# A change to a kernel

A Trainium2 kernel in Tile for eight cores. Each change is traced through the code before it is run; then its result is given, and at the end why.

## The inputs

From the reference program:

~~~python
D_MODEL = 1024
BATCH = 1
SEQ = 512
DEPTH = 1
ATTN_HEADS = 8
ATTN_HEAD_DIM = 64
ATTN_WIDTH = ATTN_HEADS * ATTN_HEAD_DIM
KV_LATENT = 128
IDX_HEADS = 8
IDX_HEAD_DIM = 64
TOPK_MAX = 256
Q_BLOCK = 128
POOL_WINDOWS = (2, 4, 8, 16)
POOL_GROUP = 128
POOL_WIDTH = len(POOL_WINDOWS) * POOL_GROUP
N_EXPERTS = 32
TOP_K_EXPERTS = 4
D_FF = 1024
SWIGLU_LIMIT = 7.0
SWIGLU_ALPHA = 1.702
MOE_BLOCK = 128
DEEPNORM_ALPHA = (2.0 * DEPTH) ** 0.25
DEEPNORM_BETA = (8.0 * DEPTH) ** -0.25
LN_EPS = 1e-5
N_MOD = 6
IN_SIZES = (ATTN_WIDTH, KV_LATENT, IDX_HEADS * IDX_HEAD_DIM, IDX_HEAD_DIM, IDX_HEADS, POOL_WIDTH, 2 * D_MODEL)
IN_COLS = sum(IN_SIZES)
kernel_name = 'hybrid_dsa_pool_moe_deepnorm_block'
_drawn_inputs = setup_float32
def setup_float32(seed: int = 0) -> dict:
    key = jax.random.key(0)
    ks = jax.random.split(key, 24)
    f32 = jnp.float32
    L, D, E, F, R = DEPTH, D_MODEL, N_EXPERTS, D_FF, KV_LATENT
    nrm = lambda k, shape, s: jax.random.normal(k, shape, f32) * s
    return {
        'x': nrm(ks[0], (BATCH, SEQ, D), 1.0),
        'c': nrm(ks[1], (BATCH, D), 1.0),
        'w_ada': nrm(ks[2], (L, D, N_MOD * D), 0.5 * D ** -0.5),
        'b_ada': nrm(ks[3], (L, N_MOD * D), 0.01),
        'w_in': nrm(ks[4], (L, D, IN_COLS), D ** -0.5),
        'kv_norm_g': 1.0 + nrm(ks[5], (L, R), 0.02),
        'w_uk': nrm(ks[6], (L, R, ATTN_HEADS, ATTN_HEAD_DIM), R ** -0.5),
        'w_uv': nrm(ks[7], (L, R, ATTN_HEADS, ATTN_HEAD_DIM), R ** -0.5),
        'w_pool_group': nrm(ks[8], (L, len(POOL_WINDOWS), POOL_GROUP, POOL_GROUP), POOL_GROUP ** -0.5),
        'pool_scale': 1.0 + nrm(ks[9], (L, POOL_WIDTH), 0.02),
        'w_branch_attn': nrm(ks[10], (L, ATTN_WIDTH, D), ATTN_WIDTH ** -0.5),
        'w_branch_pool': nrm(ks[11], (L, POOL_WIDTH, D), POOL_WIDTH ** -0.5),
        'w_out': nrm(ks[12], (L, D, D), D ** -0.5 * DEEPNORM_BETA),
        'ln1_g': 1.0 + nrm(ks[13], (L, D), 0.02),
        'ln1_b': nrm(ks[14], (L, D), 0.02),
        'w_router': nrm(ks[15], (L, D, E), D ** -0.5),
        'b_router': nrm(ks[16], (L, E), 0.01),
        'w_gate_up': nrm(ks[17], (L, E, D, 2 * F), D ** -0.5),
        'b_gate_up': nrm(ks[18], (L, E, 2 * F), 0.01),
        'w_down': nrm(ks[19], (L, E, F, D), F ** -0.5 * DEEPNORM_BETA),
        'b_down': nrm(ks[20], (L, E, D), 0.01),
        'ln2_g': 1.0 + nrm(ks[21], (L, D), 0.02),
        'ln2_b': nrm(ks[22], (L, D), 0.02),
    }
def setup_float32(seed=0):
    import zlib
    import numpy as np
    out = dict(_drawn_inputs(seed))
    spreads = {}
    factors = {'b_ada': 5.966,
     'kv_norm_g': 34.57,
     'pool_scale': 119.619,
     'b_router': 22.889,
     'b_gate_up': 55.741,
     'b_down': 39.512,
     'ln2_g': 21.023,
     'ln2_b': 21.408}
    for name, (base, spread) in spreads.items():
        noise = np.random.default_rng([zlib.crc32(name.encode()), seed]).standard_normal(out[name].shape)
        drawn = base * np.exp(spread * noise) if base else spread * noise
        out[name] = __import__('jax').numpy.asarray(drawn.astype(out[name].dtype))
    for name, factor in factors.items():
        out[name] = (out[name] * factor).astype(out[name].dtype)
    return out
def setup_inputs():
    return {k: jnp.asarray(v).astype(jnp.bfloat16) for k, v in setup_float32(0).items()}
~~~

## The kernel

This version passes the check below. Parts that the changes do not touch are left out, as marked.

~~~python
# ... lines 1 to 5 stand in the diff
ALU = mybir.AluOpType
ACTF = mybir.ActivationFunctionType
GROUPS = [list(range(8))]
# ... lines 9 to 14 stand in the diff
    return {
        "w_ada": (None, None, A),
        "w_gate_up": (None, A, None, None),
        "b_gate_up": (None, A, None),
        "w_down": (None, A, None, None),
    }
def kernel(tc, ins, outs):
    nc = tc.nc
    V, S, G, T, SP = nc.vector, nc.scalar, nc.gpsimd, nc.tensor, nc.sync
    pid = V.partition_id()
    from contextlib import ExitStack
    es = ExitStack()
    with es:
        P0 = es.enter_context(tc.sbuf_pool(name="p0", bufs=1))
        PS = es.enter_context(tc.psum_pool(name="ps", bufs=8))
        SA = es.enter_context(tc.sbuf_pool(name="sa", bufs=1))
        WT = es.enter_context(tc.sbuf_pool(name="wt", bufs=1))
        def wt(shape, dt, name, off, bufs=1, tag=None):
            return WT.tile(shape, dt, name=name, tag=tag or name, bufs=bufs, offset=int(off * 1024))
        def ps(shape, dt=F32):
            return PS.tile(shape, dt, name="ps", tag="ps")
        def bc(ap, n):
            return ap.unsqueeze(2).broadcast_to([ap.shape[0], ap.shape[1], n])
        wgu = [None] * 4
        wdn = [None] * 4
        es1 = ExitStack()
        ST = es1.enter_context(tc.sbuf_pool(name="st", bufs=1))
        ET = mybir.EngineType
# ... lines 43 to 63 left out
        def load(out, in_, depth=3, after=None):
            d = SP.dma_start(out=out, in_=in_)
            if len(chain) >= depth:
                tc.add_manual_dep(d.ins, chain[-depth].ins.name, sync_dep, reason="bounds the DMA queue ahead of exchanges")
            if after is not None:
                tc.add_manual_dep(d.ins, after.ins.name, sync_dep, reason="keeps the queue free for an exchange")
# ... lines 70 to 74 left out
        with tc.manual_schedule(engines={ET.PE, ET.DVE, ET.Activation, ET.Pool, ET.SP}):
# ... lines 76 to 110 left out
            dum = P0.tile([128, 1], F32, name="dum")
            V.memset(dum[:], 0.0)
            S.activation(dum[:], dum[:], ACTF.Tanh)
            ident = P0.tile([128, 128], BF, name="ident")
# ... lines 115 to 117 left out
            x1cm = tc.collective(replica_groups=GROUPS, shared_outs=[mall[:]], sems=1)
# ... lines 119 to 136 left out
            epst = P0.tile([128, 1], F32, name="epst")
            V.memset(epst[:], EPS)
# ... lines 139 to 141 left out
            qib = ST.tile([128, 4, 2, 128], BF, name="qib")
            V.memset(qib[:], 0.0)
            qb = ST.tile([128, 4, 128], BF, name="qb", tag="qb")
            V.memset(qb[:], 0.0)
            cst = ST.tile([128, 960], BF, name="cst", tag="cst")
            V.memset(cst[:], 0.0)
            xT = ST.tile([128, 8, 528], BF, name="xT", tag="xT")
# ... lines 149 to 156 left out
            mtmp = P0.tile([128, 6, 2], F32, name="mtmp")
            V.tensor_copy(mtmp[:], pmod[:])
            V.tensor_tensor(mown[:], mtmp[:, :, 0], mtmp[:, :, 1], op=ALU.add)
            for b in (0, 64, -64):
# ... lines 161 to 176 stand in the diff
            x1c.wait_inc(x1c.sems[0], 16, acquire=[mall[:]])
            x1cm.__exit__(None, None, None)
            G.tensor_copy(kp[:], kpi[:])
            hm = P0.tile([128, 1], F32, name="hm")
            V.tensor_copy(hm[:], hms[:, bass.ds(pid, 1)])
            nhm = P0.tile([128, 1], F32, name="nhm")
            V.tensor_scalar(nhm[:], hm[:], -1.0, 1.0, op0=ALU.mult, op1=ALU.add)
            rcf = ST.tile([128, 16], F32, name="rcf")
            V.tensor_copy(rcf[:], rci[:])
            rc = ST.tile([128, 4, 64], F32, name="rc")
            rcd = ST.tile([128, 4, 16], F32, name="rcd")
            for g, w in enumerate((2, 4, 8, 16)):
                V.memset(rc[:, g, :], 1.0 / w)
                V.tensor_scalar(rcd[:, g, :], rcf[:], float(w), float(w), op0=ALU.min, op1=ALU.subtract)
# ... lines 191 to 197 stand in the diff
                pt = ps([128, 512], BF)
                for c in range(4):
                    T.transpose(pt[:, 128 * c:128 * c + 128], xr[:, c, 128 * k:128 * k + 128], ident[:])
                if k % 2:
                    V.tensor_copy(xT[:, k, 16:528], pt[:])
                else:
                    S.copy(xT[:, k, 16:528], pt[:])
            pva = ps([128, 48], BF)
            T.transpose(pva[:], vpa[:], ident[0:48, 0:48])
            bada = P0.tile([128, 48], F32, name="bada")
            V.tensor_copy(bada[:], pva[:])
            xo = ST.tile([128, 8, 80], BF, name="xo")
            V.tensor_copy(xo[:], xT[:, :, bass.ds(pid * 64, 80)])
            mod = P0.tile([128, 48], F32, name="mod")
            V.tensor_tensor(mod[:], mall[:].rearrange("p r f -> p (r f)"), bada[:], op=ALU.add)
            sc1 = P0.tile([128, 8], F32, name="sc1")
            V.tensor_scalar(sc1[:], mod[:, 8:16], 1.0, None, op0=ALU.add)
            sh1 = mod[:, 0:8]
            kw32 = SA.tile([128, 8, 64], F32, name="kw32", tag="kw32", offset=38912)
            V.tensor_tensor(kw32[:], wqi[:, :, 512:576], bc(sc1[:], 64), op=ALU.mult)
            kwh = SA.tile([128, 8, 2, 64], BF, name="kwh", tag="kwh", offset=34816)
            kwl = SA.tile([128, 8, 2, 64], BF, name="kwl", tag="kwl", offset=36864)
            for d in range(2):
                S.copy(kwh[:, :, d, :], kw32[:])
# ... lines 222 to 282 left out
            for g in range(4):
# ... lines 284 to 289 left out
                else:
                    rl = ST.tile([128, 512], F32, name="rl", tag="rl", bufs=2)
                    S.activation(rl[:], pd[:], ACTF.Relu)
                    V.scalar_tensor_tensor(acc[:], rl[:], wi[:, g:g + 1], acc[:], op0=ALU.mult, op1=ALU.add)
            psc2 = ps([128, 512])
            T.matmul(psc2[:], ddt[:], acc[:], start=True, stop=True)
            scr = ST.tile([128, 512], F32, name="scr", tag="t5")
            V.tensor_tensor(scr[:], psc2[:], cau[:], op=ALU.add)
        tc.no_sync_barrier()
        hall = P0.tile([128, 4, 1024], BF, name="hall")
        gall = P0.tile([128, 4, 32], BF, name="gall")
        x2cm = tc.collective(replica_groups=GROUPS, shared_outs=[hall[:], gall[:]], sems=2)
        x2c = x2cm.__enter__()
        t1b = tc.manual_schedule(engines={ET.PE, ET.DVE, ET.Activation, ET.Pool})
        t1b.__enter__()
        mx = P0.tile([128, 8], F32, name="mx")
        selb = ST.tile([128, 512], BF, name="selb", tag="t1")
# ... lines 307 to 309 left out
        V.tensor_scalar(selb[:], scr[:], -2.0e38, NEG, op0=ALU.is_gt, op1=ALU.mult)
        pv = ps([128, 40], BF)
        T.transpose(pv[:, 0:NV], vp[0:NV, :], ident[0:NV, 0:NV])
        vT = P0.tile([128, 40], F32, name="vT")
# ... lines 314 to 320 stand in the diff
            for k in range(8):
                xc = xT[:, k, 16 + 128 * c:144 + 128 * c]
                T.matmul(pc[:, c, :], xc, cwh[:, k, :], start=k == 0, stop=False)
                T.matmul(pc[:, c, :], xc, cwl[:, k, :], start=False, stop=False)
            for k in range(8):
                for i in range(2):
                    T.matmul(pc[:, c, :], shb[:, k, i, :], wck[:, k, :], start=False, stop=k == 7 and i == 1)
# ... lines 328 to 331 left out
        csq = ST.tile([128, 4, 128], BF, name="csq", tag="t10")
        ssq = P0.tile([128, 4], F32, name="ssq")
        for c in range(4):
            S.activation(csq[:, c, :], pc[:, c, :], ACTF.Square, accum_out=ssq[:, c:c + 1])
        mhalf = P0.tile([128, 4], F32, name="mhalf")
        G.memset(mhalf[:], -0.5)
        G.tensor_scalar(ssq[:], ssq[:], 1.0 / 128.0, EPS, op0=ALU.mult, op1=ALU.add)
        G.tensor_tensor(ssq[:], ssq[:], mhalf[:], op=ALU.pow)
        u32 = ST.tile([128, 4, 80], F32, name="u32")
        S.copy(u32[:], pu[:])
        puk = ps([128, 512], BF)
        for g in range(4):
            T.transpose(puk[:, 128 * g:128 * g + 128], wuk[:, 128 * g:128 * g + 128], ident[:])
# ... lines 345 to 353 left out
        for hf in range(2):
# ... lines 355 to 389 left out
        for hf in range(2):
# ... lines 391 to 394 left out
            S.activation(gt[:, 8 * hf:8 * hf + 8, :], pg[:], ACTF.Tanh, scale=0.5)
# ... lines 396 to 398 left out
        yp = ST.tile([128, 4, 64], BF, name="yp")
        for g in range(4):
            S.activation(yp[:, g, :], pyp[:, g, :], ACTF.Copy, scale=vcol("pool_scale", 4)[:, g:g + 1])
# ... lines 402 to 405 left out
        mp = ST.tile([128, 8, 64], F32, name="mp", tag="t7")
        bp = ST.tile([128, 8, 64], F32, name="bp", tag="t8")
        S.copy(bp[:], pbp[:])
        G.tensor_tensor(mp[:], gt[:, 8:16, :], bp[:], op=ALU.mult)
        G.tensor_tensor(mp[:], mp[:], bp[:], op=ALU.add)
        sc2 = P0.tile([128, 8], F32, name="sc2")
        G.tensor_scalar(sc2[:], mod[:, 32:40], 1.0, None, op0=ALU.add)
        g1h = P0.tile([128, 8], F32, name="g1h")
        G.tensor_scalar(g1h[:], mod[:, 16:24], 0.5, None, op0=ALU.mult)
        hA = P0.tile([128, 8], F32, name="hA")
        G.tensor_tensor(hA[:], vcol("ln1_g", 8), sc2[:], op=ALU.mult)
# ... lines 417 to 423 stand in the diff
        bT = P0.tile([128, 4, 16], F32, name="bT")
        S.copy(bT[:].rearrange("p a b -> p (a b)"), pbt[:])
        G.tensor_scalar(bT[:, :, 8:16], bT[:, :, 8:16], 1.0, None, op0=ALU.add)
        sm = P0.tile([128, 4], F32, name="sm")
        rs = P0.tile([128, 4], F32, name="rs")
        pp2 = ST.tile([128, 2, 4, 512], BF, name="pp2", tag="xT")
# ... lines 430 to 432 left out
        S.activation(dum[:], epst[:], ACTF.Exp)
        for g in range(4):
            T.matmul(pls[g][:], ident[:], selb[:], start=False, stop=True)
            V.tensor_reduce(mxg[:, g:g + 1], pls[g][:], axis=mybir.AxisListType.X, op=ALU.max, negate=True)
            S.activation(pr[:, g, :], pls[g][:], ACTF.Exp, bias=mxg[:, g:g + 1], accum_out=sm[:, g:g + 1])
        for g in range(4):
            V.reciprocal(rs[:, g:g + 1], sm[:, g:g + 1])
            V.tensor_scalar(pr[:, g, :], pr[:, g, :], rs[:, g:g + 1], None, op0=ALU.mult)
        pps = [ps([128, 512], BF) for c in range(4)]
        for g in range(4):
            for c in range(4):
                T.transpose(pps[c][:, 128 * g:128 * g + 128], pr[:, g, 128 * c:128 * c + 128], ident[:])
        for c in range(4):
            (V.tensor_copy if c % 2 else S.copy)(prT[:, c, :], pps[c][:])
        ol = ST.tile([128, 512], BF, name="ol", tag="t10")
        ya = ST.tile([128, 4, 64], BF, name="ya")
        for hf in range(2):
            cs = slice(256 * hf, 256 * hf + 256)
# ... lines 451 to 453 left out
            if hf:
                S.activation(ol[:, cs], pol[:], ACTF.Copy, scale=vcol("kv_norm_g", 1))
            else:
                V.tensor_scalar(ol[:, cs], pol[:], vcol("kv_norm_g", 1), None, op0=ALU.mult)
        for hf in range(2):
# ... lines 459 to 461 left out
                T.matmul(pya[:, gg, :], wuv[:, 128 * g:128 * g + 128], ol[:, 128 * g:128 * g + 128], start=True, stop=True)
            cp = S.copy if hf else V.tensor_copy
            cp(ya[0:64, 2 * hf:2 * hf + 2, :], pya[0:64, :, 0:64])
# ... lines 465 to 471 stand in the diff
            for j in range(4 * hf, 4 * hf + 4):
                for k in range(4):
                    T.matmul(pba[:, j % 4, :], wba[:, k, 128 * j:128 * j + 128], ya[:, k, :], start=k == 0, stop=k == 3)
            V.scalar_tensor_tensor(ma[:, js, :], gt[:, js, :], 1.0, pba[:], op0=ALU.add, op1=ALU.mult)
            V.tensor_tensor(mix[:, js, :], ma[:, js, :], mp[:, js, :], op=ALU.add)
        es1.close()
        wo = wt([128, 8, 1024], BF, "wo", 0)
        wov = ins["w_out"][0].rearrange("(k p) f -> p k f", p=128)
        for h in range(4):
            load(wo[:, 2 * h:2 * h + 2, :], wov[:, 2 * h:2 * h + 2, :])
        def load_expert(e, a, b, after=None):
            wgu[e], wdn[e] = a, b
            gv = ins["w_gate_up"][0, e].rearrange("(k p) f -> p k f", p=128)
            dv = ins["w_down"][0, e].rearrange("(k p) f -> p k f", p=128)
            for c in (0, 2, 1, 3):
                for h in range(2):
                    load(a[:, 4 * h:4 * h + 4, 512 * c:512 * c + 512], gv[:, 4 * h:4 * h + 4, 512 * c:512 * c + 512], after=after)
                    after = None
            for c in range(2):
                for h in range(2):
                    load(b[:, 4 * h:4 * h + 4, 512 * c:512 * c + 512], dv[:, 4 * h:4 * h + 4, 512 * c:512 * c + 512])
        load_expert(0, SA.tile([128, 8, 2048], BF, name="wguA", tag="wguA", offset=0), SA.tile([128, 8, 1024], BF, name="wdnA", tag="wdnA", offset=32768))
        load_expert(1, wt([128, 8, 2048], BF, "wguC", 35.125), wt([128, 8, 1024], BF, "wdnC", 67.125))
        SB = es.enter_context(tc.sbuf_pool(name="sb", bufs=1, reuse_waits="tile"))
        def layernorm_T(psum_half, gain, base, zz, zs, out):
            pst = ps([128, 128])
            halves = [psum_half(0), psum_half(1)]
            for hf in range(2):
                js = slice(4 * hf, 4 * hf + 4)
                V.tensor_tensor(zz[:, js, :], halves[hf], bc(gain[:, js], 64), op=ALU.mult)
                V.tensor_tensor(zz[:, js, :], zz[:, js, :], base[:, js, :], op=ALU.add)
                S.copy(zs[:, js, 0, :], zz[:, js, :])
                V.tensor_tensor(zs[:, js, 1, :], zz[:, js, :], zz[:, js, :], op=ALU.mult)
                for k in range(4 * hf, 4 * hf + 4):
                    T.matmul(pst[:], onemb[:], zs[:, k].rearrange("p a b -> p (a b)"), start=k == 0, stop=k == 7)
            st = P0.tile([128, 2, 64], F32, name="lnst", bufs=2)
            V.tensor_copy(st[:].rearrange("p a b -> p (a b)"), pst[:])
            vr = P0.tile([128, 64], F32, name="lnvr", bufs=2)
            V.tensor_tensor(vr[:], st[:, 0, :], st[:, 0, :], op=ALU.mult)
            V.tensor_tensor(vr[:], st[:, 1, :], vr[:], op=ALU.subtract)
            V.tensor_scalar(vr[:], vr[:], 0.0, EPS, op0=ALU.max, op1=ALU.add)
            S.activation(vr[:], vr[:], ACTF.Sqrt)
            V.tensor_tensor(out, zz[:], st[:, 0, :].unsqueeze(1).broadcast_to([128, 8, 64]), op=ALU.subtract)
            V.reciprocal(vr[:], vr[:])
            V.tensor_tensor(out, out, vr[:].unsqueeze(1).broadcast_to([128, 8, 64]), op=ALU.mult)
# ... lines 517 to 535 left out
        for hf in range(2):
# ... lines 537 to 552 left out
        V.tensor_scalar(nm1[:], m8[:, 0:1], -1.0, None, op0=ALU.mult)
        V.memset(m8[:, 4:8], 3.0e38)
# ... lines 555 to 557 left out
        S.activation(ex[:], lgt[:], ACTF.Exp, bias=nm1[:])
        V.scalar_tensor_tensor(ex[:], lw[:], -2.0e38, ex[:], op0=ALU.is_lt, op1=ALU.mult)
        sg = P0.tile([64, 1], F32, name="sg")
        V.tensor_reduce(sg[:], ex[:], axis=mybir.AxisListType.X, op=ALU.add)
        V.reciprocal(sg[:], sg[:])
        go = P0.tile([64, 32], BF, name="go")
        V.tensor_scalar(go[:], ex[:], sg[:], None, op0=ALU.mult)
        t1b.__exit__(None, None, None)
        x2c.remote_dma_broadcast_einops(hall[:], h2o[:], remote_sem=x2c.sems[0], repeat="R (c i) d -> S (R i) c d", sizes={"c": 4, "i": 16})
        x2c.remote_dma_broadcast_einops(gall[:], go[:], remote_sem=x2c.sems[1], repeat="R (c i) d -> S (R i) c d", sizes={"c": 4, "i": 16})
        x2c.wait_inc(x2c.sems[1], 16, acquire=[gall[:]])
        x2c.wait_inc(x2c.sems[0], 16, acquire=[hall[:]])
        x2cm.__exit__(None, None, None)
        pgt_ = ps([32, 64], BF)
        T.transpose(pgt_[:], go[:], ident[0:64, 0:64])
        goT = P0.tile([32, 64], BF, name="goT")
        S.copy(goT[:], pgt_[:])
# ... lines 575 to 581 stand in the diff
        G.tensor_tensor(x1[:], nT[:], bc(vcol("ln1_g", 8), 64), op=ALU.mult)
# ... lines 583 to 593 stand in the diff
            T.matmul(ppos[:, d:4, :].rearrange("p a b -> p (a b)"), ones[:], mk[:, 0:4 - d, :].rearrange("p a b -> p (a b)"), start=False, stop=d == 3)
        pos = P0.tile([128, 4, 4], F32, name="pos")
        V.scalar_tensor_tensor(pos[:], ppos[:], 1.0, mk[:], op0=ALU.add, op1=ALU.mult)
# ... lines 597 to 622 stand in the diff
            tag = tag or name
            if tag not in mo_tags:
                n = 1
                for d in shape[1:]:
                    n *= d
                n = n * (2 if dt == BF else 4)
                n = (n + 31) // 32 * 32
                mo_tags[tag] = mo_off[0]
# ... lines 631 to 774 stand in the diff
~~~

## The check

Each version is built for the chip and then run in the instruction-level simulator with its race detector on. The run must end, and the outputs must be finite and agree with the reference within bounds. A version can fail by a data race, a semaphore race, a deadlock, NaN or inf, wrong values, a read of memory that it has not written, or a refusal by the build. The simulator fills memory that was never written with NaN and refuses most reads of bytes that still belong to an earlier tile. Tile gives a tile its slot at its first write; tiles of one tag take their slots in the order in which the code first writes them, while other ready work may be reordered; a deadlock over slots is found when the kernel is built. The race detector takes semaphore waits and drains, with what follows from them, as order. Queue order serves between TensorE's matmuls and transposes, except in the row-tile case below; on another engine it does not order a compute instruction's write after an earlier compute instruction's read, whatever the distance. It also counts as data races, when nothing orders them, two engines on one PSUM bank and 32-partition quadrant, reads included; two matmuls from different row tiles of one tiling mode into one bank and quadrant; and two Pool instructions in which different Q7 cores both read or both write the same 16 partitions, the cores being counted from each operand's start partition. A wait on an engine's compute instruction covers its earlier compute instructions. Most reads of SBUF or PSUM bytes last written under another tensor's name are refused, padding included.

## Change 1, to the kernel above

~~~diff
--- before.py
+++ after.py
@@ -1,5 +1,6 @@
 from concourse import mybir
 import concourse.bass as bass
+from concourse.dve_ops import TENSOR_MUL_SAT
 BF = mybir.dt.bfloat16
 F32 = mybir.dt.float32
 I32 = mybir.dt.int32
@@ -9,6 +10,8 @@
 ALPHA = 2.0 ** 0.25
 EPS = 1e-5
 NEG = -1.0e30
+CAP = 192
+STEP = 208
 REPL = -3.0e38
 def input_shard_spec():
     A = ("core_a", "core_b", "hbm")
@@ -161,16 +164,16 @@
                 G.affine_select(ddt[:], ddt[:], [[-1, 128]], ALU.not_equal, 1.0, base=b, channel_multiplier=1)
             for hf in range(2):
                 G.affine_select(cst[64 * hf:64 * hf + 64, :], cst[64 * hf:64 * hf + 64, :], [[-1, 960]], ALU.is_ge, NEG, base=448, channel_multiplier=1)
-            iot_i = ST.tile([128, 128], I32, name="iot_i", tag="iot_i")
-            G.iota(iot_i[:], [[1, 128]], base=1, channel_multiplier=0)
-            iot = P0.tile([128, 128], F32, name="iot")
+            iot_i = ST.tile([128, CAP], I32, name="iot_i", tag="iot_i")
+            G.iota(iot_i[:], [[1, CAP]], base=1, channel_multiplier=0)
+            iot = P0.tile([128, CAP], F32, name="iot")
             G.tensor_copy(iot[:], iot_i[:])
             G.affine_select(tri[:], tri[:], [[1, 128]], ALU.is_gt, 0.0, base=0, channel_multiplier=-1)
             rci = ST.tile([128, 16], I32, name="rci")
             G.iota(rci[:], [[1, 16]], base=1, channel_multiplier=0)
             x1c.remote_dma_broadcast_einops(mall[:], mown[:], remote_sem=x1c.sems[0], repeat="R p f -> S p R f")
             kpi = ST.tile([33, 512], I32, name="kpi", tag="t3")
-            kp = P0.tile([33, 512], BF, name="kp")
+            kp = ST.tile([33, 512], BF, name="kp")
             G.memset(kpi[:], 0)
             G.iota(kpi[0:1, :], [[256, 2], [0, 256]], base=0, channel_multiplier=0)
             G.iota(kpi[32:33, :], [[0, 2], [1, 256]], base=0, channel_multiplier=0)
@@ -191,7 +194,7 @@
             for g, w in enumerate((2, 4, 8, 16)):
                 V.tensor_scalar(rcd[:, g, :], rcd[:, g, :], nhm[:], float(w), op0=ALU.mult, op1=ALU.add)
             V.reciprocal(rc[:, :, 0:16], rcd[:])
-            al = P0.tile([33, 4, 128], BF, name="al")
+            al = ST.tile([33, 4, 128], BF, name="al")
             for h in range(8):
                 V.memset(al[:, h // 2, (h % 2) * 64:(h % 2) * 64 + 64], 2.0 ** -(h + 1))
             for k in range(8):
@@ -314,7 +317,7 @@
         S.copy(vT[:, 0:NV], pv[:, 0:NV])
         def vcol(nm, n):
             return vT[:, vec[nm]:vec[nm] + n]
-        shb = ST.tile([128, 8, 2, 128], BF, name="shb", tag="t2")
+        shb = SA.tile([128, 8, 2, 128], BF, name="shb", tag="shb", offset=22016)
         G.tensor_copy(shb[:], shl[:].unsqueeze(3).broadcast_to([128, 8, 2, 128]))
         pc = ps([128, 4, 128])
         for c in range(4):
@@ -417,7 +420,7 @@
         hB = P0.tile([128, 8], F32, name="hB")
         G.tensor_tensor(hB[:], vcol("ln1_b", 8), sc2[:], op=ALU.mult)
         G.tensor_tensor(hB[:], hB[:], mod[:, 24:32], op=ALU.add)
-        axo = P0.tile([128, 8, 64], F32, name="axo")
+        axo = wt([128, 8, 64], F32, "axo", 31.125)
         G.tensor_scalar(axo[:], xo[:, :, 16:80], ALPHA, None, op0=ALU.mult)
         pbt = ps([128, 64], BF)
         T.transpose(pbt[:], bgu[:], ident[0:64, 0:64])
@@ -465,7 +468,7 @@
             cp(ya[64:128, 2 * hf:2 * hf + 2, :], pya[64:128, :, 64:128])
         S.activation(dum[:], epst[:], ACTF.Sqrt)
         ma = ST.tile([128, 8, 64], F32, name="ma", tag="t8")
-        mix = P0.tile([128, 8, 64], BF, name="mix")
+        mix = wt([128, 8, 64], BF, "mix", 17.125)
         for hf in range(2):
             js = slice(4 * hf, 4 * hf + 4)
             pba = ps([128, 4, 64])
@@ -575,7 +578,7 @@
         pbd = ps([128, 8, 64])
         for j in range(8):
             T.matmul(pbd[:, j, :], bdn[:, 128 * j:128 * j + 128], goT[:], start=True, stop=True)
-        x1 = P0.tile([128, 8, 64], F32, name="x1")
+        x1 = wt([128, 8, 64], F32, "x1", 33.125)
         bs = P0.tile([128, 8, 64], F32, name="bs")
         S.copy(bs[:], pbd[:])
         G.tensor_tensor(bs[:], bs[:], bc(mod[:, 40:48], 64), op=ALU.mult)
@@ -583,11 +586,11 @@
         G.tensor_tensor(x1[:], x1[:], bc(vcol("ln1_b", 8), 64), op=ALU.add)
         G.tensor_scalar(x1[:], x1[:], ALPHA, None, op0=ALU.mult)
         G.tensor_tensor(bs[:], bs[:], x1[:], op=ALU.add)
-        gow = P0.tile([128, 4, 4], BF, name="gow")
-        gowi = V.tensor_copy(gow[:], gall[:, :, bass.ds(pid * 4, 4)])
+        gowf = P0.tile([128, 4, 4], F32, name="gowf")
+        gowi = V.tensor_copy(gowf[:], gall[:, :, bass.ds(pid * 4, 4)])
         load_expert(2, SB.tile([128, 8, 2048], BF, name="wguB"), SB.tile([128, 8, 1024], BF, name="wdnB"), after=gowi)
         mk = P0.tile([128, 4, 4], BF, name="mk")
-        V.tensor_scalar(mk[:], gow[:], 0.0, None, op0=ALU.is_gt)
+        V.tensor_scalar(mk[:], gowf[:], 0.0, None, op0=ALU.is_gt)
         ppos = ps([128, 4, 4])
         T.matmul(ppos[:].rearrange("p a b -> p (a b)"), tri[:], mk[:].rearrange("p a b -> p (a b)"), start=True, stop=False)
         for d in range(1, 4):
@@ -597,26 +600,21 @@
         pcn = ps([128, 4])
         for c in range(4):
             T.matmul(pcn[:], ones[:], mk[:, c, :], start=c == 0, stop=c == 3)
-        cnf = P0.tile([128, 5, 4], F32, name="cnf")
-        V.tensor_copy(cnf[:, 4, :], pcn[:])
-        for j in range(4):
-            V.tensor_scalar(cnf[:, j, :], pcn[:], -128.0 * j, 1.0, op0=ALU.add, op1=ALU.max)
-        V.tensor_scalar(cnf[:, 0:4, :], cnf[:, 0:4, :], 128.0, None, op0=ALU.min)
-        cni = P0.tile([128, 21], I32, name="cni")
-        V.tensor_copy(cni[:, 0:20], cnf[:].rearrange("p a b -> p (a b)"))
-        cmx = P0.tile([128, 1], F32, name="cmx")
-        V.tensor_reduce(cmx[:], cnf[:, 4, 1:4], axis=mybir.AxisListType.X, op=ALU.max)
-        V.tensor_copy(cni[:, 20:21], cmx[:])
-        why = "the loaded values are clamped on DVE"
-        _, nrow = nc.values_load_multi_w_load_instructions(cni[0:1, 0:4], engines=[ET.PE, ET.DVE, ET.Activation], min_val=1, max_val=128, skip_runtime_bounds_check_because=why)
-        _, cnt = nc.values_load_multi_w_load_instructions(cni[0:1, 16:21], min_val=0, max_val=512, skip_runtime_bounds_check_because="a count of 512 one-hot bits")
-        def set_shape(i, n):
-            T.move_shape([T.shape_register(i)], [((1, n), (0, 1), (0, 1), (0, 1))])
-            for eng in (V, S):
-                eng.move_shape([eng.shape_register(i)], [((1, n), (128, 4), (0, 1), (0, 1))])
-            V.move_shape([V.shape_register(8 + i)], [((1, n), (0, 1), (0, 1), (0, 1))])
+        cnf = P0.tile([128, 9], F32, name="cnf")
+        V.tensor_copy(cnf[:, 4:8], pcn[:])
+        V.tensor_scalar(cnf[:, 0:4], pcn[:], 1.0, float(CAP), op0=ALU.max, op1=ALU.min)
+        V.tensor_reduce(cnf[:, 8:9], cnf[:, 4:8], axis=mybir.AxisListType.X, op=ALU.max)
+        cni = P0.tile([128, 9], I32, name="cni")
+        V.tensor_copy(cni[:], cnf[:])
+        _, nrow = nc.values_load_multi_w_load_instructions(cni[0:1, 0:4], engines=[ET.PE, ET.DVE, ET.Activation], min_val=1, max_val=CAP, skip_runtime_bounds_check_because="the loaded values are clamped on DVE")
+        _, cnt = nc.values_load_multi_w_load_instructions(cni[0:1, 4:9], min_val=0, max_val=512, skip_runtime_bounds_check_because="a count of 512 one-hot bits")
+        Z = (0, 1)
         for e in range(4):
-            set_shape(e, nrow[e])
+            n = nrow[e]
+            T.move_shape([T.shape_register(e)], [((1, n), Z, Z, Z)])
+            V.move_shape([V.shape_register(e), V.shape_register(4 + e)], [((1, n), (STEP, 2), Z, Z), ((1, n), Z, Z, Z)])
+            V.move_shape([V.shape_register(8 + e)], [((1, n), (2 * CAP, 2), Z, Z)])
+            S.move_shape([S.shape_register(e), S.shape_register(4 + e)], [((1, n), (STEP, 2), Z, Z), ((1, n), (2 * CAP, 2), Z, Z)])
         mo_off = [0.0]
         mo_tags = {}
         def mo(shape, dt, name, tag=None, bufs=1):
@@ -631,144 +629,222 @@
                 mo_off[0] += n * bufs / 1024.0
                 assert mo_off[0] <= 35.125, mo_off
             return wt(shape, dt, name, mo_tags[tag], bufs=bufs, tag=tag)
-        yacc = mo([128, 8, 512], BF, "yacc")
-        gbuf = mo([128, 2, 4, 128], BF, "gbuf")
-        sbuf = mo([128, 2, 4, 128], BF, "sbuf")
-        lbuf = mo([128, 2, 4, 128], BF, "lbuf")
-        yT = mo([128, 8, 128], BF, "yT")
-        for t in (gbuf, sbuf, lbuf, yT, yacc):
-            G.memset(t[:], 0.0)
-        def moe_gather(e, j, sr):
-            sel = mo([128, 4, 128], BF, f"sel{e}_{j}", tag="sel", bufs=2)
+        yacc = P0.tile([128, 8, 512], BF, name="yacc")
+        yT = mo([128, 8, 2 * CAP], BF, "yT")
+        G.memset(yT[:], 0.0)
+        MULBIG = 3.0e38
+        def mul(out, a, b):
+            V.custom_op(TENSOR_MUL_SAT, out=out, in0=a, in1=b, s0=MULBIG, s1=-MULBIG)
+        def gather(e):
+            sel = mo([128, 4, CAP], BF, f"sel{e}", tag="sel", bufs=2)
             for c in range(4):
-                if j == 0:
-                    V.tensor_scalar(sel[:, c, :], iot[:], pos[:, c, e:e + 1], None, op0=ALU.is_equal)
+                V.tensor_scalar(sel[:, c, :], iot[:], pos[:, c, e:e + 1], None, op0=ALU.is_equal)
+            tr, vr, ar = T.shape_register(e), V.shape_register(e), S.shape_register(e)
+            xe = mo([128, 8, STEP], BF, f"xe{e}", tag="xe", bufs=2)
+            for q in range(4):
+                px = ps([128, 2, STEP])
+                for kk in range(2):
+                    k = 2 * q + kk
+                    for c in range(4):
+                        o, i_ = px[:, kk, 0:CAP], sel[:, c, :]
+                        if e:
+                            o, i_ = o.shape_from_register(tr), i_.shape_from_register(tr)
+                        T.matmul(o, hall[:, c, 128 * k:128 * k + 128], i_, start=c == 0, stop=c == 3)
+                o, i_ = xe[:, 2 * q:2 * q + 2, 0:CAP], px[:, :, 0:CAP]
+                if q % 2:
+                    V.tensor_copy(o.shape_from_register(vr), i_.shape_from_register(vr)) if e else V.tensor_copy(o, i_)
                 else:
-                    V.tensor_scalar(sel[:, c, :], iot[:], 128.0 * j, pos[:, c, e:e + 1], op0=ALU.add, op1=ALU.is_equal)
-            tr, vr, ar = T.shape_register(sr), V.shape_register(sr), S.shape_register(sr)
-            xe = mo([128, 8, 128], BF, f"xe{e}_{j}", tag="xe", bufs=2)
-            for hf in range(2):
-                px = ps([128, 4, 128])
-                for kk in range(4):
-                    k = 4 * hf + kk
-                    for c in range(4):
-                        T.matmul(px[:, kk, :].shape_from_register(tr), hall[:, c, 128 * k:128 * k + 128], sel[:, c, :].shape_from_register(tr), start=c == 0, stop=c == 3)
-                if hf:
-                    V.tensor_copy(xe[:, 4:8, :].shape_from_register(vr), px[:].shape_from_register(vr))
+                    S.activation(o.shape_from_register(ar), i_.shape_from_register(ar), ACTF.Copy) if e else S.copy(o, i_)
+            return xe
+        def gate_up(e, xe):
+            tr, vr, v1, ar = T.shape_register(e), V.shape_register(e), V.shape_register(4 + e), S.shape_register(e)
+            act = mo([128, 8, STEP], BF, f"act{e}", tag="act")
+            for q in range(4):
+                pgt = ps([128, 2, STEP])
+                pln = ps([128, 2, STEP])
+                for (pt_, off) in ((pgt, 0), (pln, 8)):
+                    for jj in range(2):
+                        col = 128 * (off + 2 * q + jj)
+                        for k in range(8):
+                            T.matmul(pt_[:, jj, 0:CAP].shape_from_register(tr), wgu[e][:, k, col:col + 128], xe[:, k, 0:CAP].shape_from_register(tr), start=k == 0, stop=k == 7)
+                g_ = mo([128, 2, STEP], BF, f"g{e}_{q}", tag="g_", bufs=2)
+                s_ = mo([128, 2, STEP], BF, f"s{e}_{q}", tag="s_", bufs=2)
+                l_ = mo([128, 2, STEP], BF, f"l{e}_{q}", tag="l_")
+                for jj in range(2):
+                    b = bT[:, e, 2 * q + jj:2 * q + jj + 1]
+                    V.tensor_scalar(g_[:, jj, 0:CAP].shape_from_register(v1), pgt[:, jj, 0:CAP].shape_from_register(v1), b, 7.0, op0=ALU.add, op1=ALU.min)
+                gv, sv, lv = [t[:, :, 0:CAP] for t in (g_, s_, l_)]
+                S.activation(sv.shape_from_register(ar), gv.shape_from_register(ar), ACTF.Sigmoid, scale=1.702)
+                for jj in range(2):
+                    b = bT[:, e, 8 + 2 * q + jj:8 + 2 * q + jj + 1]
+                    V.tensor_scalar(l_[:, jj, 0:CAP].shape_from_register(v1), pln[:, jj, 0:CAP].shape_from_register(v1), b, 8.0, op0=ALU.add, op1=ALU.min)
+                gv, sv, lv = [t.shape_from_register(vr) for t in (gv, sv, lv)]
+                V.tensor_scalar(lv, lv, -6.0, None, op0=ALU.max)
+                mul(lv, lv, gv)
+                mul(act[:, 2 * q:2 * q + 2, 0:CAP].shape_from_register(vr), lv, sv)
+            return act
+        def down(e, act):
+            tr, vr, v8, ar, a4 = T.shape_register(e), V.shape_register(e), V.shape_register(8 + e), S.shape_register(e), S.shape_register(4 + e)
+            sl = slice(CAP * (e % 2), CAP * (e % 2) + CAP)
+            for q in range(4):
+                py = ps([128, 2, STEP])
+                for jj in range(2):
+                    jd = 2 * q + jj
+                    for k in range(8):
+                        T.matmul(py[:, jj, 0:CAP].shape_from_register(tr), wdn[e][:, k, 128 * jd:128 * jd + 128], act[:, k, 0:CAP].shape_from_register(tr), start=k == 0, stop=k == 7)
+                o, i_ = yT[:, 2 * q:2 * q + 2, sl], py[:, :, 0:CAP]
+                if q % 2:
+                    V.tensor_copy(o.shape_from_register(v8), i_.shape_from_register(vr))
                 else:
-                    S.activation(xe[:, 0:4, :].shape_from_register(ar), px[:].shape_from_register(ar), ACTF.Copy)
-            return sel, xe
-        def moe_ffn(e, j, sr, sel, xe, sfx):
-            tr, vr, ar, v1 = T.shape_register(sr), V.shape_register(sr), S.shape_register(sr), V.shape_register(8 + sr)
+                    S.activation(o.shape_from_register(a4), i_.shape_from_register(ar), ACTF.Copy)
+        def gated_select(pair):
+            sg_ = mo([128, 4, 2 * CAP], BF, f"selg{pair}", tag="selg")
+            for ee in range(2):
+                e = 2 * pair + ee
+                for c in range(4):
+                    G.tensor_scalar(sg_[:, c, CAP * ee:CAP * ee + CAP], iot[:], pos[:, c, e:e + 1], gowf[:, c, e:e + 1], op0=ALU.is_equal, op1=ALU.mult)
+            return sg_
+        def sel_t(sg_, b):
             pt = ps([128, 512], BF)
             for c in range(4):
-                T.transpose(pt[:, 128 * c:128 * c + 128], sel[:, c, :], ident[:])
-            selT = mo([128, 512], BF, f"selT{e}_{j}", tag=f"selT{sfx}")
+                T.transpose(pt[:, 128 * c:128 * c + 128], sg_[:, c, 128 * b:128 * b + 128], ident[:])
+            selT = mo([128, 512], BF, f"selT{b}", tag=f"selT{b}")
             S.copy(selT[:], pt[:])
-            pgs = ps([128, 1])
-            for c in range(4):
-                T.matmul(pgs[:], sel[:, c, :], gow[:, c, e:e + 1], start=c == 0, stop=c == 3)
-            gs = P0.tile([128, 1], F32, name=f"gs{e}_{j}", tag="gs", bufs=2)
-            S.copy(gs[:], pgs[:])
-            act = mo([128, 8, 128], BF, f"act{e}_{j}", tag="act")
-            for hf in range(2):
-                pgt = ps([128, 4, 128])
-                pln = ps([128, 4, 128])
-                for (pt_, off) in ((pgt, 0), (pln, 8)):
-                    for jj in range(4):
-                        col = 128 * (off + 4 * hf + jj)
-                        for k in range(8):
-                            T.matmul(pt_[:, jj, :].shape_from_register(tr), wgu[e][:, k, col:col + 128], xe[:, k, :].shape_from_register(tr), start=k == 0, stop=k == 7)
-                g_, s_, l_ = gbuf[:, hf], sbuf[:, hf], lbuf[:, hf]
-                for jj in range(4):
-                    b = bT[:, e, 4 * hf + jj:4 * hf + jj + 1]
-                    V.tensor_scalar(g_[:, jj, :].shape_from_register(v1), pgt[:, jj, :].shape_from_register(v1), b, 7.0, op0=ALU.add, op1=ALU.min)
-                S.activation(s_.shape_from_register(ar), g_.shape_from_register(ar), ACTF.Sigmoid, scale=1.702)
-                for jj in range(4):
-                    b = bT[:, e, 8 + 4 * hf + jj:8 + 4 * hf + jj + 1]
-                    V.tensor_scalar(l_[:, jj, :].shape_from_register(v1), pln[:, jj, :].shape_from_register(v1), b, 8.0, op0=ALU.add, op1=ALU.min)
-                a_ = act[:, 4 * hf:4 * hf + 4, :]
-                V.scalar_tensor_tensor(a_, l_, -6.0, g_, op0=ALU.max, op1=ALU.mult)
-                V.tensor_tensor(a_, a_, s_, op=ALU.mult)
-            y = mo([128, 1024], BF, f"y{e}_{j}", tag=f"y{sfx}")
-            pys_ = [ps([128, 4, 128]), ps([128, 4, 128])]
-            for jd in range(8):
-                    for k in range(8):
-                        T.matmul(pys_[jd // 4][:, jd % 4, :].shape_from_register(tr), wdn[e][:, k, 128 * jd:128 * jd + 128], act[:, k, :].shape_from_register(tr), start=k == 0, stop=k == 7)
-            V.tensor_copy(yT[:, 0:4, :].shape_from_register(vr), pys_[0][:].shape_from_register(vr))
-            S.activation(yT[:, 4:8, :].shape_from_register(ar), pys_[1][:].shape_from_register(ar), ACTF.Copy)
+            return selT
+        def y_t(b):
+            y = mo([128, 1024], BF, f"y{b}", tag=f"y{b}")
             for hf in range(2):
                 pty = ps([128, 512], BF)
                 for jj in range(4):
-                    T.transpose(pty[:, 128 * jj:128 * jj + 128], yT[:, 4 * hf + jj, :], ident[:])
-                if hf:
-                    S.activation(y[:, 512:1024], pty[:], ACTF.Copy, scale=gs[:])
-                else:
-                    V.tensor_scalar(y[:, 0:512], pty[:], gs[:], None, op0=ALU.mult)
-            return y, selT
-        def scatter(blocks, dst):
+                    T.transpose(pty[:, 128 * jj:128 * jj + 128], yT[:, 4 * hf + jj, 128 * b:128 * b + 128], ident[:])
+                (S.copy if hf else V.tensor_copy)(y[:, 512 * hf:512 * hf + 512], pty[:])
+            return y
+        def scatter(blocks, dst, first=False):
             for k in range(8):
                 pyt = ps([128, 4, 8, 16])
                 pyf = pyt[:].rearrange("p a b c -> p (a b c)")
-                T.matmul(pyf, ident[:], yacc[:, k, :], start=True, stop=False)
+                if not first:
+                    T.matmul(pyf, ident[:], yacc[:, k, :], start=True, stop=False)
                 for b, (y, selT) in enumerate(blocks):
-                    T.matmul(pyf, y[:, 128 * k:128 * k + 128], selT[:], start=False, stop=b == len(blocks) - 1)
+                    T.matmul(pyf, y[:, 128 * k:128 * k + 128], selT[:], start=first and b == 0, stop=b == len(blocks) - 1)
                 o, view = dst(k)
                 i_ = pyt[:] if view else pyf
                 if k % 2:
                     V.tensor_copy(o, i_)
                 else:
                     S.copy(o, i_)
-        def overflow(e, j):
-            with tc.If(cnt[e] > 128 * j):
-                _, nv = nc.values_load_multi_w_load_instructions(cni[0:1, 4 * j + e:4 * j + e + 1], engines=[ET.PE, ET.DVE, ET.Activation], min_val=1, max_val=128, skip_runtime_bounds_check_because=why)
-                set_shape(4, nv[0])
-                sel, xe = moe_gather(e, j, 4)
-                blk = moe_ffn(e, j, 4, sel, xe, "o")
-                scatter([blk], lambda k: (yacc[:, k, :], False))
-                if j < 3:
-                    overflow(e, j + 1)
-        ysrc = wt([128, 8, 8, 64], BF, "ysrc", 35.125)
-        yrcv = wt([128, 8, 512], BF, "yrcv", 35.125 + 8)
-        blk0 = moe_ffn(0, 0, 0, *moe_gather(0, 0, 0), "a")
-        overflow(0, 1)
-        load_expert(3, SA.tile([128, 8, 2048], BF, name="wguA2", tag="wguA", offset=0), SA.tile([128, 8, 1024], BF, name="wdnA2", tag="wdnA", offset=32768))
-        blk1 = moe_ffn(1, 0, 1, *moe_gather(1, 0, 1), "b")
-        g2 = moe_gather(2, 0, 2)
-        scatter([blk0, blk1], lambda k: (yacc[:, k, :], False))
-        blk2 = moe_ffn(2, 0, 2, *g2, "a")
-        blk3 = moe_ffn(3, 0, 3, *moe_gather(3, 0, 3), "b")
-        with tc.If(cnt[4] > 128):
-            for e in range(1, 4):
-                overflow(e, 1)
-        scatter([blk2, blk3], lambda k: (ysrc[:, :, k, :].rearrange("p r (c i) -> p c r i", c=4), True))
-        with tc.collective(replica_groups=GROUPS, shared_outs=[yrcv[:]], sems=1) as cc:
-            cc.remote_dma_broadcast_einops(yrcv[:], ysrc[:].rearrange("p r k t -> p (r k t)"), remote_sem=cc.sems[0], rearrange="R p (S f) -> S p R f", sizes={"S": 8})
-            cc.wait_inc(cc.sems[0], 16, acquire=[yrcv[:]])
+        def to_acc(k):
+            return yacc[:, k, :], False
+        def slow_block(e, base, wg_, wd_):
+            sel = mo([128, 4, CAP], BF, f"sel{e}_{base}", tag="sel", bufs=2)
+            sg_ = mo([128, 4, 2 * CAP], BF, f"selg{e}_{base}", tag="selg")
+            for c in range(4):
+                V.tensor_scalar(sel[:, c, 0:128], iot[:, 0:128], float(base), pos[:, c, e:e + 1], op0=ALU.add, op1=ALU.is_equal)
+                V.tensor_scalar(sg_[:, c, 0:128], sel[:, c, 0:128], gowf[:, c, e:e + 1], None, op0=ALU.mult)
+            xe = mo([128, 8, STEP], BF, f"xe{e}_{base}", tag="xe", bufs=2)
+            act = mo([128, 8, STEP], BF, f"act{e}_{base}", tag="act")
+            for k in range(8):
+                px = ps([128, 128])
+                for c in range(4):
+                    T.matmul(px[:], hall[:, c, 128 * k:128 * k + 128], sel[:, c, 0:128], start=c == 0, stop=c == 3)
+                S.copy(xe[:, k, 0:128], px[:])
+            for j in range(8):
+                pgt = ps([128, 128])
+                pln = ps([128, 128])
+                for (pt_, off) in ((pgt, 0), (pln, 8)):
+                    for k in range(8):
+                        T.matmul(pt_[:], wg_[:, k, 128 * (off + j):128 * (off + j) + 128], xe[:, k, 0:128], start=k == 0, stop=k == 7)
+                g_ = mo([128, 2, STEP], BF, f"g{e}_{base}_{j}", tag="g_", bufs=2)[:, 0, 0:128]
+                s_ = mo([128, 2, STEP], BF, f"s{e}_{base}_{j}", tag="s_", bufs=2)[:, 0, 0:128]
+                l_ = mo([128, 2, STEP], BF, f"l{e}_{base}_{j}", tag="l_")[:, 0, 0:128]
+                V.tensor_scalar(g_, pgt[:], bT[:, e, j:j + 1], 7.0, op0=ALU.add, op1=ALU.min)
+                S.activation(s_, g_, ACTF.Sigmoid, scale=1.702)
+                V.tensor_scalar(l_, pln[:], bT[:, e, 8 + j:9 + j], 8.0, op0=ALU.add, op1=ALU.min)
+                V.scalar_tensor_tensor(l_, l_, -6.0, g_, op0=ALU.max, op1=ALU.mult)
+                V.tensor_tensor(act[:, j, 0:128], l_, s_, op=ALU.mult)
+            y = mo([128, 1024], BF, f"y{e}_{base}", tag="y0")
+            for hf in range(2):
+                py = ps([128, 512])
+                for k in range(8):
+                    T.matmul(py[:], act[:, k, 0:128], wd_[:, k, 512 * hf:512 * hf + 512], start=k == 0, stop=k == 7)
+                S.copy(y[:, 512 * hf:512 * hf + 512], py[:])
+            scatter([(y, sel_t(sg_, 0))], to_acc)
+        with tc.manual_schedule(engines={ET.PE, ET.DVE, ET.Activation, ET.Pool}):
+            xe0 = gather(0)
+            sg0 = gated_select(0)
+            act = gate_up(0, xe0)
+            xe1 = gather(1)
+            down(0, act)
+            load_expert(3, SA.tile([128, 8, 2048], BF, name="wguA2", tag="wguA", offset=0), SA.tile([128, 8, 1024], BF, name="wdnA2", tag="wdnA", offset=32768))
+            act = gate_up(1, xe1)
+            blk = [(y_t(0), sel_t(sg0, 0))]
+            xe2 = gather(2)
+            down(1, act)
+            sT = [sel_t(sg0, b) for b in (1, 2)]
+            sg1 = gated_select(1)
+            act = gate_up(2, xe2)
+            blk += [(y_t(b), sT[b - 1]) for b in (1, 2)]
+            scatter(blk, to_acc, first=True)
+            xe3 = gather(3)
+            down(2, act)
+            sT = [sel_t(sg1, b) for b in range(3)]
+            scatter([(y_t(0), sT[0])], to_acc)
+            with tc.If(cnt[4] > CAP):
+                for e in range(4):
+                    with tc.If(cnt[e] > CAP):
+                        wg_ = wt([128, 8, 2048], BF, f"wguS{e}", 35.125, tag="wguC")
+                        wd_ = wt([128, 8, 1024], BF, f"wdnS{e}", 67.125, tag="wdnC")
+                        SP.dma_start(out=wg_[:], in_=ins["w_gate_up"][0, e].rearrange("(k p) f -> p k f", p=128))
+                        SP.dma_start(out=wd_[:], in_=ins["w_down"][0, e].rearrange("(k p) f -> p k f", p=128))
+                        slow_block(e, CAP, wg_, wd_)
+                        with tc.If(cnt[e] > CAP + 128):
+                            slow_block(e, CAP + 128, wg_, wd_)
+                            with tc.If(cnt[e] > CAP + 256):
+                                slow_block(e, CAP + 256, wg_, wd_)
+            ysrc = wt([128, 2, 8, 4, 64], BF, "ysrc", 35.125)
+            yrcv = wt([128, 2, 8, 256], BF, "yrcv", 35.125 + 8)
+            x3cm = tc.collective(replica_groups=GROUPS, shared_outs=[yrcv[:]], sems=2)
+            x3c = x3cm.__enter__()
+            act = gate_up(3, xe3)
+            down(3, act)
+            blk = [(y_t(b), sT[b]) for b in (1, 2)]
+            S.activation(dum[:], epst[:], ACTF.Sqrt)
+            scatter(blk, lambda k: (ysrc[:, k // 4, :, k % 4, :].rearrange("p r (c i) -> p c r i", c=4), True))
+            for hf in range(2):
+                x3c.remote_dma_broadcast_einops(yrcv[:, hf], ysrc[:, hf].rearrange("p r k t -> p (r k t)"), remote_sem=x3c.sems[hf], rearrange="R p (S f) -> S p R f", sizes={"S": 8})
+            for hf in range(2):
+                x3c.wait_inc(x3c.sems[hf], 16, acquire=[yrcv[:, hf]])
+            x3cm.__exit__(None, None, None)
+        oall = wt([128, 4, 1024], BF, "oall", 35.125 + 32)
+        x4cm = tc.collective(replica_groups=GROUPS, shared_outs=[oall[:]], sems=1)
+        x4c = x4cm.__enter__()
         def pys_half(hf):
             p = ps([128, 4, 64])
             for r in range(8):
-                T.matmul(p[:].rearrange("p a b -> p (a b)"), ident[:], yrcv[:, r, 256 * hf:256 * hf + 256], start=r == 0, stop=r == 7)
+                T.matmul(p[:].rearrange("p a b -> p (a b)"), ident[:], yrcv[:, hf, r, :], start=r == 0, stop=r == 7)
             return p[:]
-        z2 = wt([128, 8, 64], F32, "z2", 35.125 + 16)
-        zs2 = wt([128, 8, 2, 64], BF, "zs2", 35.125 + 18)
-        n2 = wt([128, 8, 64], F32, "n2", 35.125 + 20)
-        S.activation(dum[:], blk3[0][:, 0:1], ACTF.Sqrt, scale=0.0)
-        layernorm_T(pys_half, mod[:, 40:48], bs, z2, zs2, n2[:])
-        o2 = wt([128, 8, 64], BF, "o2", 35.125 + 24)
-        lg2, lb2 = vcol("ln2_g", 8), vcol("ln2_b", 8)
-        for k in range(8):
-            V.tensor_scalar(o2[:, k, :], n2[:, k, :], lg2[:, k:k + 1], lb2[:, k:k + 1], op0=ALU.mult, op1=ALU.add)
-        oo = wt([64, 1024], BF, "oo", 35.125 + 25)
-        for hf in range(2):
-            po = ps([64, 512], BF)
-            for k in range(4):
-                T.transpose(po[:, 128 * k:128 * k + 128], o2[:, 4 * hf + k, :], ident[:])
-            (S.copy if hf else V.tensor_copy)(oo[:, 512 * hf:512 * hf + 512], po[:])
-        oall = wt([128, 4, 1024], BF, "oall", 35.125 + 32)
-        with tc.collective(replica_groups=GROUPS, shared_outs=[oall[:]], sems=1) as cc:
-            cc.remote_dma_broadcast_einops(oall[:], oo[:], remote_sem=cc.sems[0], repeat="R (c i) d -> S (R i) c d", sizes={"c": 4, "i": 16})
-            cc.wait_inc(cc.sems[0], 16, acquire=[oall[:]])
-        ov = outs[0][0].rearrange("(r c i) d -> r i c d", r=8, c=4)
-        for r in range(8):
-            (SP if r % 2 else S).dma_start(out=ov[r], in_=oall[16 * r:16 * r + 16, :, :])
+        with tc.manual_schedule(engines={ET.PE, ET.DVE, ET.Activation}):
+            z2 = wt([128, 8, 64], F32, "z2", 35.125 + 16)
+            zs2 = wt([128, 8, 2, 64], BF, "zs2", 35.125 + 18)
+            n2 = wt([128, 8, 64], F32, "n2", 35.125 + 20)
+            layernorm_T(pys_half, mod[:, 40:48], bs, z2, zs2, n2[:])
+            o2 = wt([128, 8, 64], BF, "o2", 35.125 + 24)
+            lg2, lb2 = vcol("ln2_g", 8), vcol("ln2_b", 8)
+            oo = wt([64, 1024], BF, "oo", 35.125 + 25)
+            for k in range(8):
+                o, i_ = o2[:, k, :].rearrange("p (c i) -> p i c", c=4), n2[:, k, :].rearrange("p (i c) -> p i c", c=4)
+                if k % 2:
+                    S.activation(o, i_, ACTF.Identity, scale=lg2[:, k:k + 1], bias=lb2[:, k:k + 1])
+                else:
+                    V.tensor_scalar(o, i_, lg2[:, k:k + 1], lb2[:, k:k + 1], op0=ALU.mult, op1=ALU.add)
+            for hf in range(2):
+                po = ps([64, 512], BF)
+                for k in range(4):
+                    T.transpose(po[:, 128 * k:128 * k + 128], o2[:, 4 * hf + k, :], ident[:])
+                (S.copy if hf else V.tensor_copy)(oo[:, 512 * hf:512 * hf + 512], po[:])
+        x4c.remote_dma_broadcast_einops(oall[:], oo[:], remote_sem=x4c.sems[0], repeat="R (c i) d -> S (R i) c d", sizes={"c": 4, "i": 16})
+        x4c.wait_inc(x4c.sems[0], 16, acquire=[oall[:]])
+        x4cm.__exit__(None, None, None)
+        ov = outs[0][0].rearrange("(p c) d -> p c d", c=4)
+        for h in range(2):
+            (SP if h else S).dma_start(out=ov[64 * h:64 * h + 64], in_=oall[64 * h:64 * h + 64])
~~~

### Trace

1. The diff, in order.
   - An import `TENSOR_MUL_SAT`, and constants `CAP = 192`, `STEP = 208`.
   - `iot_i` and `iot` widen to 192 columns. `kp` and `al` move from P0 to ST.
   - `shb` moves to SA at 22016. `axo`, `mix` and `x1` move to WT at 31.125, 17.125 and 33.125.
   - `gow` (bf16) becomes `gowf` (F32). `cnf`/`cni` shrink to 9 columns, and shape registers get two-row patterns.
   - `yacc` moves to P0. The expert code becomes `gather`, `gate_up`, `down`, `gated_select`, `sel_t`, `y_t`, `scatter`, `slow_block`, under a manual schedule.
   - The exchange of `yrcv` splits into halves with two semaphores. `oall` is entered early, and the output token order changes.

2. Counts. `cnf[:, 4:8]` takes `pcn`, `cnf[:, 0:4]` the clamp to 1..192, `cnf[:, 8:9]` the maximum of columns 4 to 7. All nine columns are written before `V.tensor_copy(cni[:], cnf[:])`. `cnt` loads `cni[0:1, 4:9]`, so `cnt[4]` is column 8, the maximum. The indices agree.

3. Shape registers. Do the steps match the tiles? V register e and S register e hold n by two rows of step 208; `xe`, `px`, `act`, `g_` and `py` all have rows of 208. V register 8+e and S register 4+e hold step 384; `yT` is `[128, 8, 2 * CAP]`, rows of 384. `down` gives `o` the 384 form and `i_` the 208 form on both engines. Register 4+e on V is one row and serves the `jj` operands. Every use matches.

4. PSUM. `ps([128, 2, STEP])` is 2*208*4 = 1664 bytes, inside a 2 KiB bank. Two groups share it: does the second `start` damage the first? With `jj = 0` all eight matmuls finish before `jj = 1` begins, and the Trainium skill's PSUM page says the first matmul of a group clears written bits, not data. The finished group keeps its sums. Each bank is read by one engine only (V for `pgt` and `pln`, V or S for `px` and `py`).

5. Unwritten columns. For e = 1 only n columns of `xe` are written, and `gate_up` reads `xe[:, k, 0:CAP].shape_from_register(tr)`, the same n. `act`, `g_`, `s_`, `l_` are alike. For e = 0 `gather` writes all 192. The transposes in `y_t` read whole 128-column blocks of `yT`, covered by `G.memset(yT[:], 0.0)`. Later leftovers are finite and meet zero rows of `selT`. `sg_` gets columns 0..191 and 192..383 before any `sel_t`. Closed.

6. Block order. Block 0 is columns 0..127 of the even expert, and `y_t(0)` follows `down(0)`. Block 1 is 128..255, across both experts; `y_t(1)` and `y_t(2)` stand after `down(1)` and before `down(2)`, which rewrites columns 0..191. The second pair does the same with `down(2)` and `down(3)`. The first `scatter` has `first=True`, so `yacc` is written before it is read.

7. Slots under the written order. `xe` has two: `xe2` is written after `gate_up(1)`, when `xe0` is done; `xe3` after `gate_up(2)`, when `xe1` is done. `act` has one: `gate_up(1)` follows `down(0)`, and so on. `selg` has one: `gated_select(1)` follows the last `sel_t(sg0, ...)`. `y0` and `selT0` are rewritten after the first `scatter`. `wguA2` is loaded after `down(0)`. No slot waits on a later reader here.

8. Slots in the overflow. `xe3` and `sT[1:3]` stay live over the `If`. `slow_block` uses `selT0` and `y0`, both released, and one `xe` slot at a time. A strict rotation of slots would meet `xe3`, but slots come from a free pool, and `xe2`'s slot is free. `wguS` takes tag `wguC`, whose last reader is `gate_up(1)`; `wdnC` ends at `down(1)`. Bases 192, 320, 448 continue the ranks without a gap.

9. Bytes of the `mo` area, in first-use order: yT 6144, sel 3072, xe 6656, selg 3072, act 3328, g_ 1664, s_ 1664, l_ 832, y0 2048, selT0..2 3072, y1 and y2 4096. The total is 35648, or 34.8125 KiB, below the asserted 35.125. `y1` and `y2` lie over `axo` and `x1`. `x1` is last read on Pool by `G.tensor_tensor(bs[:], bs[:], x1[:], op=ALU.add)`; `axo`'s last use is taken to be the first layernorm, in lines left out. Both come before the expert phase.

10. Other space. The larger changes in P0 are +8192 for `yacc`, +256 for `iot`, -1024 each for `kp`, `al`, `mix`, -2048 each for `axo`, `x1`: together about +1.3 KiB. SA 48, WT 83.125 and SB 48 KiB leave near 29 KiB of 208 for P0, whose full list is left out. Whatever stood earlier in WT at 17.125 and 31.125, or in SA at 22016, is also left out.

11. Operand rules. `G.tensor_scalar` in `gated_select` takes `pos` and `gowf`, both F32, in SBUF, so Pool touches no PSUM. `mul` has two bf16 SBUF inputs from partition 0. The custom op's body is not printed; bounds of plus and minus 3.0e38 do not bite on finite data. The split max then product equals the old `scalar_tensor_tensor`.

12. The exchange. `ysrc[:, hf]` flattens to 8*256 per partition and `"R p (S f) -> S p R f"` lands in `yrcv[:, hf]`, `[128, 8, 256]`. `scatter`'s view has c, r, i as `pyt` has. Each half has its own semaphore and wait of 16, and `pys_half` reads `yrcv[:, hf, r, :]`. Can a peer write while expert 1's weights live there? `x3c` is entered after the `If`, with `shared_outs=[yrcv[:]]` over the released `wguC`.

13. Output order. The new `ov` puts `oall[16r+i, c]` at token 64r+4i+c. `oo` row 16c+i must then be local token 4i+c. The last layer writes `o2` column 16c+i from `n2` column 4i+c. For i = 1, c = 2, column 18 takes token 6, and row 16r+1, chunk 2 is token 64r+6. Right. The two DMAs cover partitions 0..63 and 64..127.

14. ACT functions. `Identity` with pointer scale and bias computes scale*in+bias; the ScalarE page of the Trainium skill gives that form.

15. Weighing. No printed line leads to a failure. The riskiest new access is the whole-block transpose of `yT` after partial writes, closed by `G.memset(yT[:], 0.0)`. What remains open is P0's total, earlier tenants of the moved offsets, and the custom op. The forecast is a pass.

Verdict before the run: it passes the check (chance of passing: 71 in 100).

### Result

The version deadlocked.

~~~text
concourse.bass_interp.DeadlockException: Deadlock detected!
Tile xe0_192_2769 (needed by I-2753, BassTileConditionalBlock from kernel.py::792) is waiting for a slot of tag 'xe' of pool 'wt' (bufs=2); only 1 of that tag's slots is held (by xe3_2574), but this control-flow block can't start until as many are free as its body uses.
If the tiles on a line above must be live at the same time, raise bufs= for their tag or give some of them another tag.
If tiles on the same bytes must be live at the same time, give one of them other bytes, for example with offset= or a larger ring window.
Core 0, ins I-6720, InstRemoteDMABroadcastHostgenTriggerAnt from kernel.py::807 deadlocked waiting for instruction I-5730, InstDMACopy from kernel.py::797 to start in instruction I-6720
Core 0, ins I-6720, InstRemoteDMABroadcastHostgenTriggerAnt from kernel.py::807 deadlocked waiting for instruction I-4739, InstDMACopy from kernel.py::797 to start in instruction I-6720
Core 0, ins I-6720, InstRemoteDMABroadcastHostgenTriggerAnt from kernel.py::807 deadlocked waiting for instruction I-2753, BassTileConditionalBlock from kernel.py::792 to start in instruction I-6720
Core 0, ins I-6721, InstRegisterAlu from kernel.py::807 deadlocked waiting for instruction I-6720, InstRemoteDMABroadcastHostgenTriggerAnt from kernel.py::807 to start in instruction I-6721
Core 0, ins I-6725, InstMatmult from kernel.py::669 deadlocked waiting for instruction I-6057, InstMatmult from kernel.py::727 to start in instruction I-6725
Core 0, ins I-6725, InstMatmult from kernel.py::669 deadlocked waiting for instruction I-5066, InstMatmult from kernel.py::727 to start in instruction I-6725
~~~

## Trying a fix

The message says that xe0_192, needed by the conditional block I-2753, waits for tag 'xe' (bufs=2): xe3_2574 holds one slot, and the block starts only when as many are free as its body uses. `xe3 = gather(3)` stands before `with tc.If(cnt[4] > CAP)`, and its reader `gate_up(3, xe3)` after it, under the manual schedule. The several `xe{e}_{base}` tiles of `slow_block` claim both slots, so block and reader wait for each other. The change's `tag="xe", bufs=2` in `slow_block` set it off. A repair that keeps `xe3` live over the block needs bytes free across it. A third slot of 3328 bytes would take the area from 34.8125 past 35.125 KiB. Tag y1 is idle there, and its 2048 bytes are exactly 8 rows of 128. No other tag of the body is held across it.

~~~diff
--- before.py
+++ after.py
@@ -742,5 +742,5 @@
                 V.tensor_scalar(sel[:, c, 0:128], iot[:, 0:128], float(base), pos[:, c, e:e + 1], op0=ALU.add, op1=ALU.is_equal)
                 V.tensor_scalar(sg_[:, c, 0:128], sel[:, c, 0:128], gowf[:, c, e:e + 1], None, op0=ALU.mult)
-            xe = mo([128, 8, STEP], BF, f"xe{e}_{base}", tag="xe", bufs=2)
+            xe = mo([128, 8, 128], BF, f"xe{e}_{base}", tag="y1")
             act = mo([128, 8, STEP], BF, f"act{e}_{base}", tag="act")
             for k in range(8):
~~~

The block no longer asks for tag xe, so xe3 may stay live over it. The first y1 is last read by the first scatter, and the next is written by y_t(1) after the block, in full. slow_block touches only columns 0..127 of each row, and no byte is added. One slot serialises the slow blocks, whose tiles end before the next begins. The later collectives, P0's total and the custom op could still hide a fault; a pass is likelier than not. Chance of passing: 74 in 100.

The patched version passed the check.

The pass confirms that the block no longer waits on tag `xe`, so the fault is cured without undoing the change. It does not show that the overflow arms ran, and the patched version was not run on a chip. The gathered rows of `slow_block` now have one slot, that of tag `y1`, instead of two. No other printed place needs mending.

## Why change 1 failed

The deciding rule is in the message: a control-flow block "can't start until as many are free as its body uses". The body is charged as a whole, whatever is live in it at one moment.

Before the change, position protected `xe`: `moe_ffn` for `blk0` or `blk3` had read its tile before each `If`, and `g2` was gathered only after `overflow(0, 1)`.

On a chip. The build stops while the instructions are being ordered, so no program exists and nothing reaches a chip.

The trace in hindsight. Step 8 went wrong. It named the exact tile, then closed: "slots come from a free pool, and `xe2`'s slot is free". One free slot was taken to be enough because one `slow_block` has one `xe` live at a time. The block's demand as a unit was not counted.

The print gave the rest: `slow_block` is called up to three times for each of four experts with `bufs=2`, and `xe3` is created before the `If` and read after it. Step 7's "No slot waits on a later reader here" holds only for the code outside the `If`, which it left to step 8. Step 15's "No printed line leads to a failure" falls with step 8.

The sum in step 9 recounts to 35648 bytes. The example in step 13 is wrong: for i = 1, c = 2, column 16c+i is 33, not 18. It is column 33 that takes token 6, and the step's general formula and its conclusion stand.

To carry over. When a Tile `If` uses a pool tag, count the slots of that tag held by tiles created before it, not used in its body and read after it, and set the rest against all the slots its body uses, not those live at one moment.
